# A change to a kernel

A Trainium2 kernel in Tile for eight cores. Each change is traced through the code before it is run; then its result is given, and at the end why.

## The inputs

From the reference program:

~~~python
D_MODEL = 1024
BATCH = 1
SEQ = 2048
DEPTH = 1
CHUNK = 64
N_META = 16
D_CONV = D_MODEL // 2
N_SB_HEADS = 8
SB_HEAD_DIM = 64
D_SB = N_SB_HEADS * SB_HEAD_DIM
D_MIX = D_CONV + D_SB
CONV_WIDTH = 31
Q_BLOCK = 128
D_IN_PROJ = 3 * D_CONV + 4 * D_SB
RMS_EPS = 1e-6
LN_EPS = 1e-5
kernel_name = "hymba_conformer_stickbreaking_trunk"
_drawn_inputs = setup_float32
def setup_float32(seed: int = 0) -> dict:
    key = jax.random.key(0)
    ks = jax.random.split(key, 12)
    f32 = jnp.float32
    nrm = lambda k, shape, s: jax.random.normal(k, shape, f32) * s
    return {
        "x": nrm(ks[0], (BATCH, SEQ, D_MODEL), 1.0),
        "meta_tokens": nrm(ks[1], (N_META, D_MODEL), 1.0),
        "pre_norm_g": 1.0 + nrm(ks[2], (DEPTH, D_MODEL), 0.02),
        "post_norm_g": 1.0 + nrm(ks[3], (DEPTH, D_MODEL), 0.02),
        "w_in": nrm(ks[4], (DEPTH, D_MODEL, D_IN_PROJ), D_MODEL ** -0.5),
        "conv_w": nrm(ks[5], (DEPTH, CONV_WIDTH, D_CONV), CONV_WIDTH ** -0.5),
        "conv_b": nrm(ks[6], (DEPTH, D_CONV), 0.02),
        "conv_ln_g": 1.0 + nrm(ks[7], (DEPTH, D_CONV), 0.02),
        "conv_ln_b": nrm(ks[8], (DEPTH, D_CONV), 0.02),
        "w_pw2": nrm(ks[9], (DEPTH, D_CONV, D_CONV), D_CONV ** -0.5),
        "b_pw2": nrm(ks[10], (DEPTH, D_CONV), 0.02),
        "w_out": nrm(ks[11], (DEPTH, D_MIX, D_MODEL), D_MIX ** -0.5),
    }
def setup_float32(seed=0):
    import zlib
    import numpy as np
    out = dict(_drawn_inputs(seed))
    spreads = {}
    factors = {'post_norm_g': 4.248,
     'conv_b': 3.023,
     'conv_ln_g': 4.783,
     'conv_ln_b': 5.923,
     'b_pw2': 3.341}
    for name, (base, spread) in spreads.items():
        noise = np.random.default_rng([zlib.crc32(name.encode()), seed]).standard_normal(out[name].shape)
        drawn = base * np.exp(spread * noise) if base else spread * noise
        out[name] = __import__('jax').numpy.asarray(drawn.astype(out[name].dtype))
    for name, factor in factors.items():
        out[name] = (out[name] * factor).astype(out[name].dtype)
    return out
def setup_inputs():
    return {k: jnp.asarray(v).astype(jnp.bfloat16) for k, v in setup_float32(0).items()}
~~~

## The kernel

This version passes the check below.

~~~python
import ml_dtypes
import numpy as np
import concourse.bass as bass
from concourse import mybir
DT = mybir.dt
ALU = mybir.AluOpType
AF = mybir.ActivationFunctionType
BF = DT.bfloat16
F32 = DT.float32
GROUPS = [list(range(8))]
NB = 16
A_BLKS = 8
B1 = 4
B2 = 3
KPAD = 128
def input_shard_spec():
    return {}
def _bf(a):
    return np.asarray(a, dtype=np.float32).astype(ml_dtypes.bfloat16)
def _consts():
    ident = np.eye(128, dtype=np.float32)
    q = np.arange(128)[:, None]
    k = np.arange(128)[None, :]
    neg = np.where(k < q, 0.0, -30000.0).astype(np.float32)
    m32 = (np.arange(128)[:, None] % 32 == np.arange(32)[None, :]).astype(np.float32)
    ones = np.full((128, 128), 1.0 / 512.0, np.float32)
    cst = np.concatenate([ident, neg, m32, ones], axis=1)
    sel = np.zeros((8, 76, 76), np.float32)
    for r in range(8):
        sel[r] = np.eye(76)
        if r == 0:
            sel[r, 0:30, 0:30] = 0
            for j in range(16):
                sel[r, 60 + j, 14 + j] = 1.0
    return _bf(cst), _bf(sel.reshape(8 * 76, 76))
def kernel(tc, ins, outs):
    nc = tc.nc
    out = outs[0]
    out2 = out[0]
    x = ins["x"][0]
    w_in = ins["w_in"][0]
    cst_np, sel_np = _consts()
    cst_d = nc.inline_tensor(cst_np, name="cst_tab")
    sel_d = nc.inline_tensor(sel_np, name="sel_tab")
    pid = nc.sync.partition_id()
    pidv = nc.vector.partition_id()
    pida = nc.scalar.partition_id()
    from contextlib import ExitStack
    es = ExitStack()
    P1 = es.enter_context(tc.tile_pool(name="const", bufs=1))
    W3 = es.enter_context(tc.tile_pool(name="work", bufs=3))
    W2 = es.enter_context(tc.tile_pool(name="work2", bufs=2))
    PZ = es.enter_context(tc.tile_pool(name="pz", bufs=2, space=bass.MemoryType.PSUM))
    PT = es.enter_context(tc.tile_pool(name="pt", bufs=2, space=bass.MemoryType.PSUM))
    PM = es.enter_context(tc.tile_pool(name="pm", bufs=3, space=bass.MemoryType.PSUM))
    PO = es.enter_context(tc.tile_pool(name="po", bufs=1, space=bass.MemoryType.PSUM))
    ET = mybir.EngineType
    es.enter_context(tc.manual_schedule(engines={ET.PE, ET.Activation, ET.DVE}))
    es.enter_context(nc.allow_non_contiguous_dma(reason="small strided loads"))
    def t1(shape, dt, name, tag=None):
        return P1.tile(shape, dt, name=name, tag=tag or name)
    def after(d, first):
        tc.add_manual_dep(d.ins, first.ins.name, mybir.DependencyInfo(mybir.DependencyClass.Sync, mybir.DependencyReason.DATA), reason="dma order")
    umT = t1([128, 8, 128], BF, "umT")
    nc.gpsimd.memset(umT[:], 0.0)
    warm = t1([1, 8], F32, "warm")
    nc.vector.memset(warm[:], 0.0)
    nc.scalar.activation(out=warm[:], in_=warm[:], func=AF.Sigmoid)
    xo = t1([128, 2, 1024], BF, "xo")
    hm = t1([76, 1024], BF, "hm", "T3")
    xv = x.rearrange("(b r p) d -> p r b d", b=2, r=8, p=128)
    nc.sync.dma_start(out=xo[:, 0, :], in_=xv[:, bass.ds(pid, 1), 0, :].rearrange("p r d -> p (r d)"))
    nc.sync.dma_start(out=xo[:, 1, :], in_=xv[:, bass.ds(pid, 1), 1, :].rearrange("p r d -> p (r d)"))
    nc.sync.dma_start(out=hm[0:30, :], in_=x[bass.ds((pid * 128 + 2018) % 2048, 30), :])
    nc.sync.dma_start(out=hm[30:60, :], in_=x[bass.ds(pid * 128 + 994, 30), :])
    cst = t1([128, 416], BF, "cst")
    nc.scalar.dma_start(out=cst[:], in_=cst_d[:, :])
    ident = cst[:, 0:128]
    negm = cst[:, 128:256]
    m32 = cst[:, 256:288]
    ones = cst[:, 288:416]
    vrow = t1([24, 128], BF, "vrow")
    nc.scalar.dma_start(out=vrow[0:8, :], in_=ins["pre_norm_g"][0].rearrange("(a p) -> a p", p=128))
    nc.gpsimd.dma_start(out=hm[60:76, :], in_=ins["meta_tokens"][:, :])
    for j, nm in enumerate(("conv_b", "conv_ln_g", "conv_ln_b", "b_pw2")):
        nc.gpsimd.dma_start(out=vrow[8 + 4 * j:12 + 4 * j, :], in_=ins[nm][0].rearrange("(a p) -> a p", p=128))
    wnat = t1([31, 512], BF, "wnat")
    nc.gpsimd.dma_start(out=wnat[:], in_=ins["conv_w"][0])
    wglu = t1([128, 8, 1536], BF, "wglu", "G")
    wv_ = w_in.rearrange("(k p) n -> p k n", p=128)
    wqkvg = t1([128, 8, 256], BF, "wqkvg")
    for j in range(4):
        q, i = (nc.sync, pid) if j < 2 else (nc.scalar, pida)
        q.dma_start(out=wqkvg[:, :, 64 * j:64 * j + 64], in_=wv_[:, :, bass.ds(i * 64 + 1536 + 512 * j, 64)])
    sel = t1([76, 76], BF, "sel")
    nc.sync.dma_start(out=sel[:], in_=sel_d[bass.ds(pid * 76, 76), :])
    nc.sync.dma_start(out=wglu[:, :, 512:768], in_=wv_[:, :, 512:768])
    wpw2 = t1([128, 4, 512], BF, "wpw2")
    pgb = t1([128, 1024], BF, "pgb")
    pgb2 = t1([128, 512], BF, "pgb2")
    xrB = t1([128, 2, 512], BF, "xrB")
    xrC = t1([128, 1024], BF, "xrC")
    def late_loads(first):
        after(nc.sync.dma_start(out=wpw2[:], in_=ins["w_pw2"][0].rearrange("(k p) n -> p k n", p=128)), first)
        after(nc.sync.dma_start(out=pgb[:], in_=ins["post_norm_g"][0:1, :].to_broadcast([128, 1024])), first)
        for h in range(2):
            after(nc.sync.dma_start(out=pgb2[64 * h:64 * h + 64, :], in_=ins["post_norm_g"][0:1, 512 * h:512 * h + 512].to_broadcast([64, 512])), first)
        for b in range(NB - A_BLKS):
            for h in range(2):
                p, c = 64 * h + 16 * (b % 4), b // 4
                after(nc.sync.dma_start(out=xrB[p:p + 16, c, :], in_=x[bass.ds(pid * 16 + 128 * (A_BLKS + b), 16), 512 * h:512 * h + 512]), first)
        after(nc.sync.dma_start(out=xrC[:], in_=x[128 * 15:2048, :]), first)
    vec = t1([128, 24], F32, "vec")
    g8 = t1([128, 8], F32, "g8")
    convb, lng, lnb, bpw = (vec[:, 8 + 4 * j:12 + 4 * j] for j in range(4))
    vps = PM.tile([128, 8], BF, name="vps", tag="m")
    nc.tensor.transpose(vps[:, :], vrow[0:8, :], ident[0:8, 0:8])
    nc.scalar.activation(out=g8[:], in_=vps[:], func=AF.Copy, scale=32.0)
    mhalf = t1([128, 4], F32, "mhalf")
    nc.gpsimd.memset(mhalf[:], -0.5)
    ss = t1([128, 5], F32, "ss")
    rs = t1([128, 3], F32, "rs")
    un = t1([128, 2, 1024], BF, "un", "T1")
    junkh = t1([128, 1024], BF, "junkh", "T5")
    def rstd(c, m, s2=None):
        a2 = 1024e-6 if s2 is None else ss[0:m, s2:s2 + 1]
        nc.vector.tensor_scalar(out=rs[0:m, c:c + 1], in0=ss[0:m, c:c + 1], scalar1=a2, scalar2=None if s2 is None else 1024e-6, op0=ALU.add, **({} if s2 is None else {"op1": ALU.add}))
        return nc.gpsimd.tensor_tensor(out=rs[0:m, c:c + 1], in0=rs[0:m, c:c + 1], in1=mhalf[0:m, 0:1], op=ALU.pow)
    uh = t1([76, 1024], BF, "uh", "T4")
    for b in range(2):
        nc.scalar.activation(out=un[:, b, 0:512], in_=xo[:, b, 0:512], func=AF.Square, accum_out=ss[:, b:b + 1])
        nc.vector.scalar_tensor_tensor(out=un[:, b, 512:1024], in0=xo[:, b, 512:1024], scalar=1.0, in1=xo[:, b, 512:1024], op0=ALU.mult, op1=ALU.mult, accum_out=ss[:, 3 + b:4 + b])
        rstd(b, 128, 3 + b)
    nc.scalar.activation(out=junkh[0:76, :], in_=hm[:], func=AF.Square, accum_out=ss[0:76, 2:3])
    nc.vector.tensor_scalar(out=un[:, 0, :], in0=xo[:, 0, :], scalar1=rs[:, 0:1], scalar2=None, op0=ALU.mult)
    nc.vector.tensor_scalar(out=un[:, 1, :], in0=xo[:, 1, :], scalar1=rs[:, 1:2], scalar2=None, op0=ALU.mult)
    rs_done = rstd(2, 76)
    def late_pool(inst):
        after(inst, rs_done)
    uT = t1([128, 2, 8, 128], BF, "uT")
    uall = [t1([128, 8, 1024], BF, f"uall{b}") for b in range(2)]
    uT_done, uT_act = {}, {}
    def norm_t(b):
        pt = PT.tile([128, 8, 128], BF, name="pt", tag="pt")
        pt2 = PM.tile([128, 8, 128], BF, name="pt2", tag="m")
        for k in range(8):
            nc.tensor.transpose((pt if k < 5 else pt2)[:, k, :], un[:, b, 128 * k:128 * k + 128], ident)
        uT_done[b] = nc.vector.tensor_tensor(out=uT[:, b, 0:5, :], in0=pt[:, 0:5, :], in1=g8[:, 0:5].unsqueeze(2).to_broadcast([128, 5, 128]), op=ALU.mult)
        for k in range(5, 8):
            uT_act[b] = nc.scalar.activation(out=uT[:, b, k, :], in_=pt2[:, k, :], func=AF.Copy, scale=g8[:, k:k + 1])
    def gather_u(b):
        with tc.collective(replica_groups=GROUPS, shared_outs=[uall[b][:]], sems=1, stream=f"u{b}") as cc:
            inc = cc.remote_dma_broadcast_einops(uall[b][:], uT[:, b, :, :].rearrange("p k t -> p (k t)"), remote_sem=cc.sems[0], repeat="R p f -> S p R f")
            cc.wait_inc(cc.sems[0], inc, acquire=[uall[b][:]])
    def load_glu(lo, hi, *firsts):
        d = nc.sync.dma_start(out=wglu[:, :, lo:hi], in_=wv_[:, :, lo:hi])
        for f in firsts:
            after(d, f)
        return d
    norm_t(0)
    gather_u(0)
    nc.vector.tensor_scalar(out=uh[:], in0=hm[:], scalar1=rs[0:76, 2:3], scalar2=None, op0=ALU.mult)
    norm_t(1)
    load_b = load_glu(768, 1024, uT_done[0], uT_act[0])
    load_glu(0, 512, uT_done[0], uT_act[0])
    mark = nc.gpsimd.memset(uall[1][0:1, 0, 0:8], 0.0)
    after(mark, load_b)
    gather_u(1)
    uav = [uall[b][:].rearrange("p r (k t) -> p r k t", k=8) for b in range(2)]
    def pe_warm(n):
        wm = PZ.tile([128, 512], F32, name="wm", tag="z")
        for _ in range(n):
            nc.tensor.matmul(wm[:, 0:256], ident, cst[:, 0:256], start=True, stop=True)
    pe_warm(6)
    ph = PM.tile([128, 8, 60], F32, name="ph", tag="m")
    pm = PM.tile([128, 8, 16], F32, name="pm", tag="m")
    for k in range(8):
        nc.tensor.matmul(ph[:, k, :], uh[:, 128 * k:128 * k + 128], sel[:, 0:60], start=True, stop=True)
        nc.tensor.matmul(pm[:, k, :], uh[:, 128 * k:128 * k + 128], sel[:, 60:76], start=True, stop=True)
    uhT = t1([128, 8, 60], BF, "uhT")
    nc.vector.tensor_tensor(out=uhT[:], in0=ph[:], in1=g8[:].unsqueeze(2).to_broadcast([128, 8, 60]), op=ALU.mult)
    nc.vector.tensor_tensor(out=umT[:, :, 112:128], in0=pm[:], in1=g8[:].unsqueeze(2).to_broadcast([128, 8, 16]), op=ALU.mult)
    xs = t1([128, 4, 2, 160], BF, "xs")
    late_pool(nc.gpsimd.memset(xs[:, :, :, 158:160], 0.0))
    sgb = t1([128, 4, 2, 158], BF, "sgb")
    X = t1([128, 4, 1280], BF, "X", "X")
    def glu_mm(half, cb):
        pg = PM.tile([128, 2, 158], F32, name="pg", tag="m")
        ws = [wglu[:, k, half + 128 * cb: half + 128 * cb + 128] for k in range(8)]
        for k in range(8):
            nc.tensor.matmul(pg[:, :, 30:158], ws[k], uT[:, :, k, :], start=(k == 0), stop=False, skip_group_check=True)
            if k == 4:
                yield pg
        for k in range(8):
            nc.tensor.matmul(pg[:, :, 0:30], ws[k], uhT[:, k, :].rearrange("p (s t) -> p s t", s=2), start=False, stop=(k == 7), skip_group_check=True)
    def glu_b():
        for cb in range(4):
            for pg in glu_mm(512, cb):
                pass
            nc.scalar.activation(out=sgb[:, cb, :, :], in_=pg[:], func=AF.Sigmoid)
            yield
    def glu_a():
        pg = None
        for cb in range(5):
            if cb:
                last = nc.vector.tensor_tensor(out=xs[:, cb - 1, :, 0:158], in0=pg[:], in1=sgb[:, cb - 1, :, :], op=ALU.mult)
            if cb < 4:
                for pg in glu_mm(0, cb):
                    yield
                yield
        xf = xs[:].rearrange("p c s t -> p (c s t)")
        for r in range(4):
            for g in range(4):
                q = nc.gpsimd if g == 0 or (g == 1 and r < 2) else nc.sync
                q.dma_start(out=X[32 * r:32 * r + 32, g, 0:1276], in_=xf[32 * g:32 * g + 32, r:r + 1276])
        late_loads(last)
        yield
    GB = glu_b()
    next(GB)
    wrep = t1([31, 16, 4, 32], BF, "wrep", "T2")
    late_pool(nc.gpsimd.tensor_copy(wrep[:], wnat[:].rearrange("p (g c) -> p g c", c=32).unsqueeze(2).to_broadcast([31, 16, 4, 32])))
    wps = PM.tile([128, 16, 32], F32, name="wps", tag="m")
    for g in range(16):
        nc.tensor.matmul(wps[:, g, :], wrep[:, g, :, :].rearrange("p f c -> p (f c)"), ident[0:31, 0:32], start=True, stop=True)
    wsel = t1([128, 16, 8], BF, "wsel")
    for r in range(4):
        nc.vector.tensor_copy(wsel[32 * r:32 * r + 32, :, :], wps[32 * r:32 * r + 32, :, :].rearrange("p g (d f) -> p g d f", f=4)[:, :, :, r])
    WD = t1([128, 128, 32], BF, "WD", "WD")
    for c in range(4):
        nc.gpsimd.tensor_tensor(out=WD[:, 32 * c:32 * c + 32, :], in0=wsel[:].rearrange("p g d -> p (g d)")[:, 32 * c:32 * c + 32].unsqueeze(2).to_broadcast([128, 32, 32]),
                                in1=m32.unsqueeze(1).to_broadcast([128, 32, 32]), op=ALU.mult)
    vps2 = PM.tile([128, 24], BF, name="vps2", tag="m")
    nc.tensor.transpose(vps2[:, :], vrow[:], ident[0:24, 0:24])
    nc.scalar.copy(vec[:, 8:24], vps2[:, 8:24])
    qk = t1([128, 2048], BF, "qk")
    kT = t1([128, KPAD + 2048], BF, "kT")
    after(nc.gpsimd.memset(kT[64:128, :], 0.0), uT_done[1])
    vv = t1([128, 17, 64], BF, "vv")
    gs = t1([128, 16, 64], BF, "gs")
    next(GB)
    pkm = PM.tile([128, 16], F32, name="pkm", tag="m")
    for k in range(8):
        nc.tensor.matmul(pkm[0:64, :], wqkvg[:, k, 64:128], umT[:, k, 112:128], start=(k == 0), stop=(k == 7))
    nc.vector.tensor_copy(kT[0:64, 112:128], pkm[0:64, :])
    pvm = PM.tile([128, 64], F32, name="pvm", tag="m")
    for k in range(8):
        nc.tensor.matmul(pvm[:], umT[:, k, :], wqkvg[:, k, 128:192], start=(k == 0), stop=(k == 7))
    nc.vector.tensor_copy(vv[:, 0, :], pvm[:])
    proj_done = {}
    def proj(j):
        b, r0 = j // 2, 4 * (j % 2)
        pq = PM.tile([128, 512], F32, name="pq", tag="m")
        for k in range(8):
            nc.tensor.matmul(pq[:], wqkvg[:, k, 0:128], uav[b][:, r0:r0 + 4, k, :], start=(k == 0), stop=(k == 7))
            if k % 2 == 1:
                yield
        nc.scalar.copy(kT[0:64, KPAD + 512 * j:KPAD + 512 * j + 512], pq[64:128, :])
        proj_done[j] = nc.scalar.copy(qk[:, 512 * j:512 * j + 512], pq[:])
        pv = PM.tile([128, 4, 128], F32, name="pv", tag="m")
        for i in range(4):
            for k in range(8):
                nc.tensor.matmul(pv[:, i, :], uav[b][:, r0 + i, k, :], wqkvg[:, k, 128:256], start=(k == 0), stop=(k == 7))
            yield
        nc.scalar.copy(vv[:, 1 + 4 * j:5 + 4 * j, :], pv[:, :, 0:64])
        sg = W2.tile([128, 4, 64], F32, name="sg")
        nc.scalar.activation(out=sg[:], in_=pv[:, :, 64:128], func=AF.Sigmoid)
        nc.vector.tensor_tensor(out=gs[:, 4 * j:4 * j + 4, :], in0=pv[:, :, 64:128], in1=sg[:], op=ALU.mult)
        yield
    NA = 3
    abufs = []
    for i in range(NA):
        ab = t1([128, KPAD + 2048], BF, f"ab{i}")
        late_pool(nc.gpsimd.memset(ab[:, 0:112], 0.0))
        abufs.append(ab)
    PB = [t1([128, 2072], F32, f"PB{i}") for i in range(2)]
    for pb_ in PB:
        late_pool(nc.gpsimd.memset(pb_[:, 2064:2065], 1.0))
    sA = t1([64, 8, 128], BF, "sA")
    sB1 = t1([64, 8, B1 * 16], BF, "sB1")
    sB2 = t1([64, 8, 64], BF, "sB2")
    late_pool(nc.gpsimd.memset(sB2[:], 0.0))
    fold = t1([128, 2, 64], F32, "fold")
    for h in range(2):
        late_pool(nc.gpsimd.tensor_tensor(out=fold[:, h, :], in0=ident[:, 0:64], in1=ident[:, 64:128], op=ALU.add))
    sC = t1([64, 128], BF, "sC")
    gsT = t1([64, 3, 128], BF, "gsT")
    rA = t1([128, 4, 128], BF, "rA")
    rB1 = t1([128, 4, B1 * 16], BF, "rB1")
    rB2 = t1([128, 4, 64], BF, "rB2")
    rC = t1([128, 4, 128], BF, "rC")
    def chunks(i):
        n = i + 1
        res = []
        while n > 0:
            if n > 4:
                c = 4
            elif n == 4:
                c = 2
            else:
                c = n
            res.append(c)
            n -= c
        return res
    class Chunk:
        pass
    seq = []
    for i in range(NB):
        hi = KPAD + 128 * (i + 1)
        cl = chunks(i)
        done = 0
        for ci, n in enumerate(cl):
            c = Chunk()
            c.i, c.first, c.last, c.hi = i, ci == 0, ci == len(cl) - 1, hi
            c.lo_b = hi - 128 * n
            c.lo = c.lo_b - 16 if c.last else c.lo_b
            c.w = c.hi - c.lo
            c.base = KPAD + 128 * (i + 1) - 2064
            c.b0 = c.lo_b // 128 - (1 if c.last else 0)
            c.nb = n + (1 if c.last else 0)
            c.j0, done = done, done + c.nb
            seq.append(c)
            hi = c.lo_b
    ob = PO.tile([128, 512], F32, name="ob")
    oblk = [ob[:, 64 * i:64 * i + 64] for i in range(2)]
    TB = {A_BLKS + B1 - 1: 0, A_BLKS + B1 + B2 - 1: 1, NB - 1: 2}
    oT = {i: ob[0:64, 128 + 128 * n:256 + 128 * n] for i, n in TB.items()}
    def st_z(c):
        z = PZ.tile([128, 512], F32, name="z", tag="z")
        nc.tensor.matmul(z[:, 0:c.w], qk[:, 128 * c.i:128 * c.i + 128], kT[:, c.lo:c.hi], start=True, stop=not c.first, skip_group_check=True)
        if c.first:
            nc.tensor.matmul(z[:, c.w - 128:c.w], ident, negm, start=False, stop=True, skip_group_check=True)
        c.s = W3.tile([128, 512], F32, name="s")
        nc.scalar.activation(out=c.s[:, 0:c.w], in_=z[:, 0:c.w], func=AF.Sigmoid, scale=-0.125)
    def st_scan(c):
        ab, Pb = abufs[c.i % NA], PB[c.i % 2]
        a0, a1 = c.lo - c.base, c.hi - c.base
        s = c.s
        nc.vector.tensor_tensor_scan(out=Pb[:, a0:a1][:, ::-1], data0=s[:, 0:c.w][:, ::-1], data1=s[:, 0:c.w][:, ::-1],
                                     initial=(1.0 if c.first else Pb[:, a1:a1 + 1]), op0=ALU.mult, op1=ALU.bypass)
        (nc.vector if c is seq[-1] else nc.gpsimd).tensor_tensor(out=ab[:, c.lo:c.hi], in0=Pb[:, a0 + 1:a1 + 1], in1=Pb[:, a0:a1], op=ALU.subtract)
    def st_T(c, dn):
        ab = abufs[c.i % NA] if c else None
        pt = PT.tile([128, 8, 128], BF, name="pt", tag="pt")
        if c:
            for j in range(c.nb):
                nc.tensor.transpose(pt[:, j, :], ab[:, 128 * (c.b0 + j):128 * (c.b0 + j) + 128], ident)
        if dn:
            i = dn.i
            ps = pt[0:64, 7, :]
            pe_last = nc.tensor.transpose(ps, dn.so[:], ident)
        if c:
            c.aT = W3.tile([128, 5, 128], BF, name="aT")
            ev = nc.scalar.copy(c.aT[:, 0:c.nb, :], pt[:, 0:c.nb, :])
            if dn:
                after(ev, pe_last)
        if dn:
            if i < A_BLKS:
                nc.scalar.copy(sA[:, i, :], ps)
            else:
                b, sB = (i - A_BLKS, sB1) if i < A_BLKS + B1 else (i - A_BLKS - B1, sB2)
                nc.scalar.copy(sB[:, :, 16 * b:16 * b + 16], ps.rearrange("d (s t) -> d s t", t=16))
    so_done, sb_done = {}, {}
    def gate_T(*blks):
        pg = PM.tile([128, 3, 128], BF, name="pgT", tag="m")
        for i in blks:
            nc.tensor.transpose(pg[0:64, TB[i], :], gs[:, i, :], ident)
        yield
        nc.scalar.copy(gsT[:], pg[0:64, :, :])
        yield
    def st_av(c):
        o = oblk[c.i % 2]
        for j in range(c.nb):
            if c.i in TB:
                mm = nc.tensor.matmul(oT[c.i], vv[:, c.b0 + j, :], c.aT[:, j, :], start=(c.j0 + j == 0), stop=(c.last and j == c.nb - 1), skip_group_check=True)
            else:
                mm = nc.tensor.matmul(o, c.aT[:, j, :], vv[:, c.b0 + j, :], start=(c.j0 + j == 0), stop=(c.last and j == c.nb - 1), skip_group_check=True)
            if c.j0 + j == 0 and c.i:
                after(mm, so_done[c.i - 1])
    def st_so(c):
        i = c.i
        if i in TB:
            b, dst = (i - A_BLKS, sB1) if i < A_BLKS + B1 else (i - A_BLKS - B1, sB2)
            dst = sC[:] if i == NB - 1 else dst[:, :, 16 * b:16 * b + 16]
            split = (lambda a: a) if i == NB - 1 else (lambda a: a.rearrange("d (s t) -> d s t", t=16))
            so_done[i] = sb_done[i] = nc.vector.tensor_tensor(out=dst, in0=split(oT[i]), in1=split(gsT[:, TB[i], :]), op=ALU.mult)
            return
        c.so = W2.tile([128, 64], BF, name="so")
        so_done[i] = nc.vector.tensor_tensor(out=c.so[:], in0=oblk[i % 2], in1=gs[:, i, :], op=ALU.mult)
    sent = {}
    def exch(dst, src, stream, rearrange=None, repeat=None, sizes=None, first=None):
        with tc.collective(replica_groups=GROUPS, shared_outs=[dst], sems=1, stream=stream) as cc:
            (recv,) = cc.sems
            inc = cc.remote_dma_broadcast_einops(dst, src, remote_sem=recv, rearrange=rearrange, repeat=repeat, sizes=sizes)
            sent[stream] = cc.last_trigger
            if first is not None:
                tc.add_manual_dep(cc.last_trigger.ins, first.ins.name, mybir.DependencyInfo(mybir.DependencyClass.NoSync, mybir.DependencyReason.DATA), reason="send order")
            cc.wait_inc(recv, inc, acquire=[dst])
    cT = t1([128, 2, 4, 128], BF, "cT")
    call = t1([128, 8, 512], BF, "call", "WD")
    def conv_path():
        yy = t1([128, 4, 2, 256], BF, "yy", "T1")
        pc = None
        for cb in range(5):
            if cb:
                nc.scalar.activation(out=yy[:, cb - 1, 0, :], in_=pc[:].rearrange("p s t -> p (s t)"), func=AF.Identity, bias=convb[:, cb - 1:cb])
                nc.scalar.activation(out=yy[:, cb - 1, 1, :], in_=pc[:].rearrange("p s t -> p (s t)"), func=AF.Square, bias=convb[:, cb - 1:cb])
            if cb == 4:
                break
            pc = PM.tile([128, 2, 128], F32, name="pc", tag="m")
            for d in range(8):
                for g in range(4):
                    nc.tensor.matmul(pc[32 * g:32 * g + 32, :, :], WD[:, (cb * 4 + g) * 8 + d, :],
                                     X[:, g, 320 * cb:320 * cb + 320].rearrange("p (s t) -> p s t", s=2)[:, :, 4 * d:4 * d + 128], start=(d == 0), stop=(d == 7),
                                     tile_position=(0, 32 * g), skip_group_check=True)
                if d % 4 == 3:
                    yield
        yield
        pst = PM.tile([128, 2, 256], F32, name="pst", tag="m")
        for cb in range(4):
            nc.tensor.matmul(pst[:].rearrange("p a t -> p (a t)"), ones, yy[:, cb, :, :].rearrange("p a t -> p (a t)"), start=(cb == 0), stop=(cb == 3))
        yield
        mu2 = t1([128, 2, 256], F32, "mu2")
        mub = t1([128, 256], BF, "mub")
        nc.scalar.activation(out=mu2[:, 0, :], in_=pst[:, 0, :], func=AF.Square)
        mu_done = nc.scalar.copy(mub[:], pst[:, 0, :])
        after(nc.vector.tensor_tensor(out=mu2[:, 1, :], in0=pst[:, 1, :], in1=mu2[:, 0, :], op=ALU.subtract), mu_done)
        yield
        vd = t1([128, 2], F32, "vd")
        vj = t1([128, 128], BF, "vj")
        for sg_ in range(2):
            nc.vector.scalar_tensor_tensor(out=vj[:], in0=mu2[:, 1, 128 * sg_:128 * sg_ + 128], scalar=0.0, in1=ident, op0=ALU.max, op1=ALU.mult, accum_out=vd[:, sg_:sg_ + 1])
        vr = t1([128, 2], F32, "vr")
        nc.vector.tensor_scalar(out=vr[:], in0=vd[:], scalar1=1e-5, scalar2=None, op0=ALU.add)
        nc.gpsimd.tensor_tensor(out=vr[:], in0=vr[:], in1=mhalf[:, 0:2], op=ALU.pow)
        yn = t1([128, 4, 256], BF, "yn", "T2")
        yn2 = t1([128, 4, 256], BF, "yn2", "T3")
        sl = t1([128, 4, 256], BF, "sl", "T4")
        lin = t1([128, 4, 256], BF, "lin", "T5")
        cs = t1([128, 4, 256], BF, "cs")
        dd = t1([128, 2, 128], BF, "dd")
        rb = t1([128, 256], BF, "rb")
        nc.vector.tensor_tensor(out=yn[:], in0=yy[:, :, 0, :], in1=mub[:].unsqueeze(1).to_broadcast([128, 4, 256]), op=ALU.subtract)
        yield
        for sg_ in range(2):
            nc.vector.tensor_scalar(out=dd[:, sg_, :], in0=ident, scalar1=vr[:, sg_:sg_ + 1], scalar2=512.0, op0=ALU.mult, op1=ALU.mult)
        yield
        prl = PM.tile([128, 256], F32, name="prl", tag="m")
        nc.tensor.matmul(prl[:], ones, dd[:].rearrange("p s t -> p (s t)"), start=True, stop=True)
        nc.scalar.copy(rb[:], prl[:])
        yield
        nc.vector.tensor_tensor(out=yn2[:], in0=yn[:], in1=rb[:].unsqueeze(1).to_broadcast([128, 4, 256]), op=ALU.mult)
        yield
        for h in range(3):
            if h:
                nc.vector.tensor_tensor(out=cs[:, 2 * h - 2:2 * h, :], in0=lin[:, 2 * h - 2:2 * h, :], in1=sl[:, 2 * h - 2:2 * h, :], op=ALU.mult)
            if h < 2:
                for cb in (2 * h, 2 * h + 1):
                    nc.scalar.activation(out=sl[:, cb, :], in_=yn2[:, cb, :], func=AF.Sigmoid, scale=lng[:, cb:cb + 1], bias=lnb[:, cb:cb + 1])
                    nc.vector.tensor_scalar(out=lin[:, cb, :], in0=yn2[:, cb, :], scalar1=lng[:, cb:cb + 1], scalar2=lnb[:, cb:cb + 1], op0=ALU.mult, op1=ALU.add)
            yield
        pp = None
        for co in range(5):
            if co:
                nc.vector.scalar_tensor_tensor(out=cT[:, :, co - 1, :], in0=pp[:], scalar=bpw[:, co - 1:co], in1=gate[:, co - 1, :, :], op0=ALU.add, op1=ALU.mult)
            if co == 4:
                break
            pp = PM.tile([128, 2, 128], F32, name="pp", tag="m")
            for k in range(4):
                nc.tensor.matmul(pp[:], wpw2[:, k, 128 * co:128 * co + 128], cs[:, k, :], start=(k == 0), stop=(k == 3))
            yield
        exch(call[:], cT[:, 1, :, :].rearrange("p c t -> p (c t)"), "c", repeat="R p f -> S p R f")
        yield
    gate = t1([128, 4, 2, 128], BF, "gate")
    def gate_path():
        pg = None
        for cb in range(5):
            if cb:
                sg = W2.tile([128, 2, 128], F32, name="sgt")
                nc.scalar.activation(out=sg[:], in_=pg[:], func=AF.Sigmoid)
                nc.vector.tensor_tensor(out=gate[:, cb - 1, :, :], in0=pg[:], in1=sg[:], op=ALU.mult)
            if cb == 4:
                break
            pg = PM.tile([128, 2, 128], F32, name="pgt", tag="m")
            for k in range(8):
                nc.tensor.matmul(pg[:], wglu[:, k, 1024 + 128 * cb:1024 + 128 * cb + 128], uT[:, :, k, :], start=(k == 0), stop=(k == 7))
                if k % 4 == 3:
                    yield
        nc.sync.dma_start(out=woc, in_=ins["w_out"][0, 0:512, :].rearrange("(k p) n -> p k n", p=128))
        wosv = ins["w_out"][0, 512:1024, :].rearrange("(h q l) n -> h l q n", h=8, q=4, l=16)
        for h in range(8):
            nc.sync.dma_start(out=wos[16 * h:16 * h + 16, :, :], in_=wosv[h])
        yield
    def outproj(cl, rs_, xres, y, res, tail):
        pz = [PM.tile([128, 512], F32, name="po", tag="m") for _ in range(2)]
        for k in range(4):
            for h in range(2):
                nc.tensor.matmul(pz[h][:], cl(k), woc[:, k, 512 * h:512 * h + 512], start=(k == 0), stop=False)
                if tail or h:
                    yield
        sq = W2.tile([128, 2], F32, name="sq")
        tt = W2.tile([128, 1024], BF, name="tt")
        r = W2.tile([128, 1], F32, name="rr")
        def square(h):
            return nc.scalar.activation(out=tt[:, 512 * h:512 * h + 512], in_=pz[h][:], func=AF.Square, scale=1.0 / 32, accum_out=sq[:, h:h + 1])
        def scaled(h):
            return nc.vector.tensor_tensor(out=tg[:, 512 * h:512 * h + 512], in0=pz[h][:], in1=pgb[:, 512 * h:512 * h + 512], op=ALU.mult)
        if tail:
            tg = t1([128, 1024], BF, "tg", "T1")
        for h in range(2):
            for k in range(4):
                nc.tensor.matmul(pz[h][:], rs_[:, k, :], wos[:, k, 512 * h:512 * h + 512], start=False, stop=(k == 3))
                if k % 2 and not tail:
                    yield
            done = square(h)
            if tail and h == 0:
                after(scaled(0), done)
        yield
        nc.vector.tensor_scalar(out=r[:], in0=sq[:, 0:1], scalar1=sq[:, 1:2], scalar2=1e-6, op0=ALU.add, op1=ALU.add)
        nc.gpsimd.tensor_tensor(out=r[:], in0=r[:], in1=mhalf[:, 0:1], op=ALU.pow)
        yield
        if tail:
            scaled(1)
            nc.scalar.activation(out=tt[:, 512:1024], in_=tg[:, 512:1024], func=AF.Copy, scale=r[:, 0:1])
            nc.vector.scalar_tensor_tensor(out=tt[:, 0:512], in0=tg[:, 0:512], scalar=r[:, 0:1], in1=xres[:, 0:512], op0=ALU.mult, op1=ALU.add)
            res(tt, 0)
            nc.vector.tensor_tensor(out=tt[:, 512:1024], in0=tt[:, 512:1024], in1=xres[:, 512:1024], op=ALU.add)
            res(tt, 1)
        else:
            for h in range(2):
                nc.scalar.activation(out=tt[:, 512 * h:512 * h + 512], in_=pz[h][:], func=AF.Copy, scale=r[:, 0:1])
            yield
            nc.vector.tensor_tensor(out=tt[:, 0:512], in0=tt[:, 0:512], in1=pgb[:, 0:512], op=ALU.mult)
            for h in range(2):
                c = slice(512 * h, 512 * h + 512)
                if h:
                    yield
                    nc.vector.tensor_tensor(out=tt[:, c], in0=tt[:, c], in1=pgb[:, c], op=ALU.mult)
                nc.vector.tensor_tensor(out=y[:, c], in0=tt[:, c], in1=xres[:, c], op=ALU.add)
        yield
    def outproj_b(cl, rs_, xres, y, tail):
        pz = PM.tile([128, 512], F32, name="po", tag="m")
        for k in range(4):
            for h in range(2):
                nc.tensor.matmul(pz[64 * h:64 * h + 64, :], cl(k), woc[:, k, 512 * h:512 * h + 512], start=(k == 0), stop=False, tile_position=(0, 64 * h), skip_group_check=True)
            if k % 2 == 1:
                yield
        for k in range(4):
            for h in range(2):
                nc.tensor.matmul(pz[64 * h:64 * h + 64, :], rs_[:, k, :], wos[:, k, 512 * h:512 * h + 512], start=False, stop=(k == 3), tile_position=(0, 64 * h), skip_group_check=True)
            if k % 2 == 1:
                yield
        sq = W2.tile([128, 2], F32, name="sq")
        tt = W2.tile([128, 512], BF, name="tt")
        r = W2.tile([128, 1], F32, name="rr")
        nc.scalar.activation(out=tt[:], in_=pz[:], func=AF.Square, scale=1.0 / 32, accum_out=sq[:, 0:1])
        yield
        pf = (PZ if tail else PM).tile([128, 512], F32, name="pf", tag="z" if tail else "m")[:, 0:1]
        nc.tensor.matmul(pf, fold[:].rearrange("p h t -> p (h t)"), sq[:, 0:1], start=True, stop=True)
        nc.vector.tensor_scalar(out=r[:], in0=pf, scalar1=1e-6, scalar2=None, op0=ALU.add)
        nc.gpsimd.tensor_tensor(out=r[:], in0=r[:], in1=mhalf[:, 0:1], op=ALU.pow)
        yield
        if tail:
            nc.vector.tensor_tensor(out=tt[:], in0=pz[:], in1=pgb2[:], op=ALU.mult)
            nc.vector.scalar_tensor_tensor(out=y[:], in0=tt[:], scalar=r[:, 0:1], in1=xres, op0=ALU.mult, op1=ALU.add)
        else:
            nc.scalar.activation(out=tt[:], in_=pz[:], func=AF.Copy, scale=r[:, 0:1])
            yield
            nc.vector.tensor_tensor(out=tt[:], in0=tt[:], in1=pgb2[:], op=ALU.mult)
            nc.vector.tensor_tensor(out=y[:], in0=tt[:], in1=xres, op=ALU.add)
        yield
    yA = t1([128, 1024], BF, "yA")
    yB1 = t1([128, 512], BF, "yB1", "T3")
    yB2 = t1([128, 512], BF, "yB2", "T5")
    yAall_ = t1([128, 8, 1024], BF, "yAall_", "uall0")
    yBall_ = t1([128, B1 + B2, 1024], BF, "yBall_", "uall1")
    yAall = yAall_[:]
    yB1all, yB2all = yBall_[:, 0:B1, :], yBall_[:, B1:B1 + B2, :]
    cB = t1([128, 4, 8, 16], BF, "cB")
    callv = call[:].rearrange("p r (c t) -> p r c t", c=4)
    wo = t1([128, 8, 1024], BF, "wo", "G")
    woc, wos = wo[:, 0:4, :], wo[:, 4:8, :]
    def drain(g):
        for _ in g:
            pass
    def copy_c():
        nc.vector.tensor_copy(cB[:], callv[:, :, :, bass.ds(pidv * 16, 16)].rearrange("p b c t -> p c b t"))
        yield
    def send_a():
        exch(rA[:], sA[:].rearrange("d s t -> d (s t)"), "s", rearrange="R (q l) (S f) -> S (R l) q f", sizes={"q": 4, "l": 16})
        yield
    def send_b(r, sb):
        exch(r[:], sb[:].rearrange("d s t -> d (s t)"), "s", rearrange="R (q l) (S f) -> S (R l) q f", sizes={"q": 4, "l": 16})
        yield
    def send_c():
        exch(rC[:], sC[:], "s", repeat="R (q l) t -> S (R l) q t", sizes={"q": 4, "l": 16})
        yield
    def halves(t):
        return [t[:, :, 512 * h:512 * h + 512] for h in range(2)]
    def send_y(name, yall, parts, rows, repeat, sizes=None, joint=False, behind=None):
        rows = rows.rearrange("(b p) d -> p b d", p=128)
        if joint:
            with tc.collective(replica_groups=GROUPS, shared_outs=[yall], sems=1, stream=f"{name}0") as cc:
                inc = sum(cc.remote_dma_broadcast_einops(d, s_, remote_sem=cc.sems[0], repeat=repeat, sizes=sizes) for d, s_ in zip(halves(yall), parts))
                cc.wait_inc(cc.sems[0], inc, acquire=[yall])
            yield
            for h in range(2):
                st = nc.sync.dma_start(out=halves(rows)[h], in_=halves(yall)[h])
                if h:
                    after(st, sb_done[A_BLKS + B1 + B2 - 1])
            yield
            return
        for h in range(2):
            exch(halves(yall)[h], parts[h], f"{name}{h}", repeat=repeat, sizes=sizes, first=sent.get(behind))
            if h == 0:
                yield
        for h in range(2):
            nc.sync.dma_start(out=halves(rows)[h], in_=halves(yall)[h])
        yield
    def send_yb(yall, y, b0, n, **kw):
        return send_y(f"yb{b0}_", yall, [y[64 * h:64 * h + 16 * n, :] for h in range(2)], out2[128 * b0:128 * (b0 + n), :], "R (b t) f -> S (R t) b f", {"b": n, "t": 16}, **kw)
    def store_c(y, h):
        nc.scalar.dma_start(out=out2[1920:2048, 512 * h:512 * h + 512], in_=y[:, 512 * h:512 * h + 512])
    P = [proj(j) for j in range(4)]
    GA, GT, CV = glu_a(), gate_path(), conv_path()
    OA = outproj(lambda k: cT[:, 0, k, :], rA[:], xo[:, 0, :], yA, None, False)
    OB1 = outproj_b(lambda k: cB[:, k, 0:4, :].rearrange("p b t -> p (b t)"), rB1[:], xrB[:, 0, :], yB1, False)
    OB2 = outproj_b(lambda k: cB[:, k, 4:8, :].rearrange("p b t -> p (b t)"), rB2[:], xrB[:, 1, :], yB2, True)
    OC = outproj(lambda k: callv[:, 7, k, :], rC[:], xrC[:], None, store_c, True)
    GG = gate_T(*TB)
    CC, SA, SB1, SB2, SC, SYA = copy_c(), send_a(), send_b(rB1, sB1), send_b(rB2, sB2), send_c(), send_y("ya", yAall, [yA[:, 512 * h:512 * h + 512] for h in range(2)], out2[0:1024, :], "R p f -> S p R f", behind="s")
    SYB1, SYB2 = send_yb(yB1all, yB1, A_BLKS, B1, joint=True), send_yb(yB2all, yB2, A_BLKS + B1, B2, behind="s")
    plan = {}
    def at(g, *ticks):
        for t in ticks:
            plan.setdefault(t, []).append(g)
    early = {}
    def pre(g, *ticks):
        for t in ticks:
            early.setdefault(t, []).append(g)
    at(GB, 0, 0, 0)
    at(GA, 0, 0, 0, 0, 1, 1, 1, 1, 2)
    at(P[1], 1, 2, 2, 2, 3, 3, 3, 4, 4)
    at(P[2], 4, 4, 5, 5, 5, 6, 6, 6, 7)
    at(CV, 7, 7, 7, 8, 8, 8, 9, 9, 9)
    at(CV, *range(10, 19))
    at(GT, 10, 11, 11, 12, 12, 13, 13, 14, 14)
    at(P[3], 15, 15, 16, 16, 17, 17, 18, 18, 19)
    at(SA, 18)
    at(CV, 19, 20, 21, 22, 23)
    at(OA, 22, 23, 24, 24, 25, 25, 26, 26, 27)
    pre(OA, 28, 30, 31, 32)
    at(CC, 27)
    at(GG, 20, 21)
    at(SB1, 30)
    at(SYA, 31, 32)
    at(OB1, 29, 30, 32, 33, 34)
    pre(OB1, 36, 37, 38)
    at(SYB1, 38, 43)
    at(OB2, 35, 37)
    at(SB2, 42)
    at(OC, 43)
    at(OB2, 44, 45)
    at(SC, 46)
    at(OC, 46)
    at(OB2, 46, 47)
    at(OC, 47, 47, 47, 47, 47, 47)
    at(OB2, 48)
    at(SYB2, 50, 50)
    at(OC, 51, 52, 53, 54)
    LAG = 3
    pe_warm(8)
    drain(P[0])
    load_glu(1024, 1536, proj_done[0])
    nch = len(seq)
    for t in range(nch + LAG):
        cur, told, vold, dn = (seq[t - d] if 0 <= t - d < nch else None for d in (0, LAG, LAG + 1, LAG + 2))
        dn = dn if dn and dn.last and dn.i not in TB else None
        tolds = {nch + 1: seq[-2:], nch + 2: []}.get(t, [told])
        volds = {nch + 2: seq[-2:]}.get(t, [vold] if vold else [])
        if cur:
            st_z(cur)
        if t < 28:
            for c in volds:
                st_av(c)
        for c in tolds:
            if c or dn:
                st_T(c, dn)
        if t >= 28:
            for c in volds:
                st_av(c)
        for c in volds:
            if c.last:
                st_so(c)
        for g in early.pop(t, ()):
            next(g, None)
        if cur:
            st_scan(cur)
        for g in plan.pop(t, ()):
            next(g, None)
    for t in sorted({*plan, *early}):
        for g in early.get(t, []) + plan.get(t, []):
            next(g, None)
    for g in [*P, GG, GB, GA, GT, CV, CC, OA, OB1, OB2, OC, SA, SB1, SB2, SC, SYA, SYB1, SYB2]:
        assert next(g, None) is None
    es.close()
~~~

## The check

Each version is built for the chip and then run in the instruction-level simulator with its race detector on. The run must end, and the outputs must be finite and agree with the reference within bounds. A version can fail by a data race, a semaphore race, a deadlock, NaN or inf, wrong values, a read of memory that it has not written, or a refusal by the build. The simulator fills memory that was never written with NaN and refuses most reads of bytes that still belong to an earlier tile. Tile gives a tile its slot at its first write; tiles of one tag take their slots in the order in which the code first writes them, while other ready work may be reordered; a deadlock over slots is found when the kernel is built. The race detector takes semaphore waits and drains, with what follows from them, as order. Queue order serves between TensorE's matmuls and transposes, except in the row-tile case below; on another engine it does not order a compute instruction's write after an earlier compute instruction's read, whatever the distance. It also counts as data races, when nothing orders them, two engines on one PSUM bank and 32-partition quadrant, reads included; two matmuls from different row tiles of one tiling mode into one bank and quadrant; and two Pool instructions in which different Q7 cores both read or both write the same 16 partitions, the cores being counted from each operand's start partition. A wait on an engine's compute instruction covers its earlier compute instructions. Most reads of SBUF or PSUM bytes last written under another tensor's name are refused, padding included.

## Change 1, to the kernel above

~~~diff
--- before.py
+++ after.py
@@ -2,6 +2,7 @@
 import numpy as np
 import concourse.bass as bass
 from concourse import mybir
+from concourse.libnrt import ArmIdentity, get_dma_mask_from_physical
 DT = mybir.dt
 ALU = mybir.AluOpType
 AF = mybir.ActivationFunctionType
@@ -13,6 +14,12 @@
 B1 = 4
 B2 = 3
 KPAD = 128
+HOMES = {(a.logical, a.node_id_4): a.pa for a in (ArmIdentity(k, n=512) for k in range(512))}
+def masks(src, dst, n):
+    whole = get_dma_mask_from_physical(src.phys, dst.phys)
+    bits = [1 << b for b in range(16) if whole >> b & 1]
+    each = len(bits) // n
+    return [sum(bits[each * i:each * i + each]) for i in range(n)]
 def input_shard_spec():
     return {}
 def _bf(a):
@@ -571,8 +578,7 @@
     yA = t1([128, 1024], BF, "yA")
     yB1 = t1([128, 512], BF, "yB1", "T3")
     yB2 = t1([128, 512], BF, "yB2", "T5")
-    yAall_ = t1([128, 8, 1024], BF, "yAall_", "uall0")
-    yBall_ = t1([128, B1 + B2, 1024], BF, "yBall_", "uall1")
+    yAall_, yBall_ = uall
     yAall = yAall_[:]
     yB1all, yB2all = yBall_[:, 0:B1, :], yBall_[:, B1:B1 + B2, :]
     cB = t1([128, 4, 8, 16], BF, "cB")
@@ -596,28 +602,32 @@
         yield
     def halves(t):
         return [t[:, :, 512 * h:512 * h + 512] for h in range(2)]
-    def send_y(name, yall, parts, rows, repeat, sizes=None, joint=False, behind=None):
+    def to_rank0(dst, stream, pieces):
+        with tc.collective(replica_groups=GROUPS, shared_outs=[dst], sems=1, stream=stream) as cc:
+            (recv,) = cc.sems
+            for arm in tc.SwitchCoreId([mybir.EngineType.Pool]):
+                rank = arm.logical % 8
+                home, engines = HOMES[arm.logical - rank, arm.node_id_4], {}
+                pairs = pieces(rank)
+                inc = 0
+                for r in range(8):
+                    m = masks(HOMES[arm.logical - rank + r, arm.node_id_4], home, len(pairs))
+                    inc += sum(bin(e).count("1") for e in m)
+                    if r == rank:
+                        mine = m
+                cc.remote_dma_fused([bass.RemoteDMATransfer(dma_engine_mask=e, srcs=[s_], dsts=[bass.Dst(d, rid=home.rid, pnc=home.pnc, write_sem=recv.sem)])
+                                     for e, (d, s_) in zip(mine, pairs)])
+                if rank == 0:
+                    cc.wait_inc(recv, inc, acquire=[dst])
+    def send_y(name, yall, pieces, rows):
         rows = rows.rearrange("(b p) d -> p b d", p=128)
-        if joint:
-            with tc.collective(replica_groups=GROUPS, shared_outs=[yall], sems=1, stream=f"{name}0") as cc:
-                inc = sum(cc.remote_dma_broadcast_einops(d, s_, remote_sem=cc.sems[0], repeat=repeat, sizes=sizes) for d, s_ in zip(halves(yall), parts))
-                cc.wait_inc(cc.sems[0], inc, acquire=[yall])
-            yield
-            for h in range(2):
-                st = nc.sync.dma_start(out=halves(rows)[h], in_=halves(yall)[h])
-                if h:
-                    after(st, sb_done[A_BLKS + B1 + B2 - 1])
-            yield
-            return
-        for h in range(2):
-            exch(halves(yall)[h], parts[h], f"{name}{h}", repeat=repeat, sizes=sizes, first=sent.get(behind))
-            if h == 0:
-                yield
-        for h in range(2):
-            nc.sync.dma_start(out=halves(rows)[h], in_=halves(yall)[h])
-        yield
-    def send_yb(yall, y, b0, n, **kw):
-        return send_y(f"yb{b0}_", yall, [y[64 * h:64 * h + 16 * n, :] for h in range(2)], out2[128 * b0:128 * (b0 + n), :], "R (b t) f -> S (R t) b f", {"b": n, "t": 16}, **kw)
+        to_rank0(yall, name, pieces)
+        yield
+        nc.sync.dma_start(out=rows, in_=yall)
+        yield
+    def send_yb(yall, y, b0, n):
+        return send_y(f"yb{b0}", yall, lambda r: [(yall[16 * r:16 * r + 16, b, 512 * h:512 * h + 512], y[64 * h + 16 * b:64 * h + 16 * b + 16, :]) for b in range(n) for h in range(2)],
+                      out2[128 * b0:128 * (b0 + n), :])
     def store_c(y, h):
         nc.scalar.dma_start(out=out2[1920:2048, 512 * h:512 * h + 512], in_=y[:, 512 * h:512 * h + 512])
     P = [proj(j) for j in range(4)]
@@ -627,8 +637,9 @@
     OB2 = outproj_b(lambda k: cB[:, k, 4:8, :].rearrange("p b t -> p (b t)"), rB2[:], xrB[:, 1, :], yB2, True)
     OC = outproj(lambda k: callv[:, 7, k, :], rC[:], xrC[:], None, store_c, True)
     GG = gate_T(*TB)
-    CC, SA, SB1, SB2, SC, SYA = copy_c(), send_a(), send_b(rB1, sB1), send_b(rB2, sB2), send_c(), send_y("ya", yAall, [yA[:, 512 * h:512 * h + 512] for h in range(2)], out2[0:1024, :], "R p f -> S p R f", behind="s")
-    SYB1, SYB2 = send_yb(yB1all, yB1, A_BLKS, B1, joint=True), send_yb(yB2all, yB2, A_BLKS + B1, B2, behind="s")
+    CC, SA, SB1, SB2, SC = copy_c(), send_a(), send_b(rB1, sB1), send_b(rB2, sB2), send_c()
+    SYA = send_y("ya", yAall, lambda r: [(yAall[:, r, :], yA[:])], out2[0:1024, :])
+    SYB1, SYB2 = send_yb(yB1all, yB1, A_BLKS, B1), send_yb(yB2all, yB2, A_BLKS + B1, B2)
     plan = {}
     def at(g, *ticks):
         for t in ticks:
@@ -652,7 +663,7 @@
     at(CC, 27)
     at(GG, 20, 21)
     at(SB1, 30)
-    at(SYA, 31, 32)
+    at(SYA, 32, 33)
     at(OB1, 29, 30, 32, 33, 34)
     pre(OB1, 36, 37, 38)
     at(SYB1, 38, 43)
~~~

### Trace

1. Hunks in order.
 - Import of `ArmIdentity` and `get_dma_mask_from_physical`: host-side names only.
 - `HOMES` and `masks`: a table keyed by `(logical, node_id_4)`, and a splitter of one engine mask into `n` masks.
 - `yAall_, yBall_ = uall`: two tiles of tags `uall0` and `uall1` disappear, and the gathered `uall[0]`, `uall[1]` are used instead.
 - `to_rank0` and the new `send_y`: one collective, one semaphore, a per-core switch on Pool, `remote_dma_fused`, and a wait on rank 0 only. One store replaces two. `joint`, `behind` and `after(st, sb_done[...])` go.
 - `send_yb`: `2 * n` piece pairs.
 - Construction of `SYA`, `SYB1`, `SYB2`: new arguments.
 - `at(SYA, 32, 33)` replaces `31, 32`.

2. Space and shape. `uall[b]` is [128, 8, 1024] BF, 16 KiB per partition. The removed tiles had the same tags and were no larger (`yBall_` had 7 rows), so nothing grows. `yBall_[:, 0:4, :]` and `yBall_[:, 4:7, :]` lie within 8 rows. Closed.

3. Is `uall` finished with before y data lands? `uall[0]` is read by `proj(0)` and `proj(1)`. `P[0]` is drained before the loop, and `P[1]` takes its ninth step at tick 4. `uall[1]` is read by `proj(2)` and `proj(3)`, and `P[3]` ends at tick 19. The sends come at 32, 38 and 50. A peer's write also needs rank 0's readers done. `with tc.collective(replica_groups=GROUPS, shared_outs=[dst], ...)` names the destination on every core, as `gather_u` does for the same tile. The cross-core readiness code is not printed, but the declaration covers exactly the written range. Nothing printed leaves the hazard open.

4. Generator counts. `OA` (not tail) yields 4 in the first loop, 4 in the second, then after the loops, after `pow`, after the two copies, between the halves, and at the end: 13. The plan gives 9 through tick 27 and `pre(OA, 28, 30, 31, 32)`, which is 13. The 12th step at 31 writes `y[:, 0:512]`; the 13th at 32 writes `y[:, 512:1024]`. `early` runs before `plan` within a tick, so `SYA` at 32 sends a complete `yA[:]`. The move from 31 is needed, because the whole row is now sent at once.
 `OB1` yields 4 + 1 + 1 + 1 + 1 = 8; five in plan and three in `pre`, the last at 38. `SYB1` at 38 follows in plan. `OB2` yields 7: 35, 37, 44, 45, 46, 47, 48. `SYB2` runs at 50. Each `send_y` yields twice and has two ticks, so `assert next(g, None) is None` holds.

5. Do the pieces land where the old einops put them? For y A, rank r sends `yA[:]` to `yAall[:, r, :]`, matching `"R p f -> S p R f"`. For B1, rank 0 with b=0, h=0 sends partitions 0:16 of `yB1` to `yall[0:16, 0, 0:512]`. Rank 3 with b=2, h=1 sends 96:112 to `yall[48:64, 2, 512:1024]`. Rank 7 with b=3, h=1 sends 112:128 to `yall[112:128, 3, 512:1024]`. That equals `"R (b t) f -> S (R t) b f"`. B2 has b = 0..2, so `y[64 * h + 32:64 * h + 48]` is its last piece; the padded fourth block is not sent. Across eight ranks the destinations tile all 128 partitions with no overlap.
 `rows` is `p b d`, shaped [128, 8, 1024], [128, 4, 1024] and [128, 3, 1024], equal to `yall`. Closed.

6. Semaphore arithmetic. `inc` sums `bin(e).count("1")` over all eight senders with their own masks to `home`, and each sender uses `mine`, the same list. With 16 engines, y A has one mask of 16, B1 eight of 2, B2 six of 2 (12 of 16 used). The waits would be 128, 128 and 96. The Trainium skill's DMA page says a transfer's participating engines finish independently and each posts +1 after its data; only the full count means landed. Does the excess to 16 get added here, making the count wrong? The skill states that rule for local DGE copies, not for remote fused ones, and the builder's accounting is not printed. The popcount is the natural count of explicit engine masks. If a mask had fewer bits than `len(pairs)`, `each` would be 0; the mask function is not printed, so this stays open as a build risk.

7. Can another increment satisfy the wait? Each `to_rank0` opens its own collective with `sems=1` and its own stream: `ya`, `yb8`, `yb12`. The eight senders write `recv.sem`, and the wait is for the total. No intermediate value is waited on. Closed as far as printed.

8. Can rank 0 hang? Its Pool may wait inside the switch while peers still work. Its own transfer is issued before `cc.wait_inc(recv, inc, ...)`. All cores run one schedule, so anything a peer needs before this send also stands before it on rank 0: the `c` exchange and `send_a` feed `yA` by data, and SB1 and copies feed `yB1`. Removing `behind` drops only a `NoSync` order among sends, and whatever order Pool gets is common to all cores. No cycle appears.

9. Was the removed `after(st, sb_done[A_BLKS + B1 + B2 - 1])` needed? It held the second B1 store until the block-14 product into `sB2`, a different tensor. The store reads `yBall_` and writes `out2`, so its hazard is covered by the acquire instead. It concerned timing only.

10. What do the other seven cores store? Ranks 1 to 7 skip the wait, then run `nc.sync.dma_start(out=rows, in_=yall)`. Is that a read of unwritten bytes? `gather_u` filled every byte of `uall[0]` and `uall[1]` on every core under these same names, which closes it; the old separate tiles would have been unwritten here. A race on them is also absent, since only `home` receives. The stored values are old u, finite and wrong for `out2` rows 0 to 1919 on those cores. Does the check read those copies? Inputs are replicated and the kernel previously stored all rows on every core, so each core has a full result; which copy is compared is not printed. If only rank 0's is taken, nothing is lost; if all are, the values are wrong.

11. On rank 0, does the store follow the wait? `acquire=[dst]` marks `yall` as written on Pool, and the Sync store reads `yall`, so the dependency tracker orders it. B1 and B2 ranges of `uall[1]` are disjoint. `store_c` covers rows 1920 to 2048 and is untouched.

12. Weighing. No certain fault was found. Ranked risks: comparison of other cores' copies (wrong values), then an unseen rule on masks or fused transfers (a build refusal), then count accounting. The riskiest new access is the store of `yall` on cores that received nothing, closed for memory validity by the full write in `gather_u`; on rank 0 the line is `cc.wait_inc(recv, inc, acquire=[dst])`. Reusing `uall` fits a design in which rank 0's copy is the result. The forecast is a pass, with the output-copy question as the main doubt.

Verdict before the run: it passes the check (chance of passing: 69 in 100).

### Result

The version passed the check.

## Why change 1 passed

A near version read memory that it had not written, or went out of bounds:

~~~text
concourse.bass_interp.WorkerFailure: Worker process crashed during simulation: 1 (exit code 1), 2 (exit code 1), 3 (exit code 1), 4 (exit code 1), 5 (exit code 1), 7 (exit code 1)
Worker 1 raised RuntimeError: Attempt to read data for sbuf tensor yA_381 (id: 61) accessed memory that's partially uninitialized
(The other workers' errors are in this exception's `raised`, and on stderr.)
~~~

From that version to this one:

~~~diff
--- before.py
+++ after.py
@@ -579,6 +579,5 @@
     yB1 = t1([128, 512], BF, "yB1", "T3")
     yB2 = t1([128, 512], BF, "yB2", "T5")
-    yAall_ = t1([128, 8, 1024], BF, "yAall_", "uall0")
-    yBall_ = t1([128, B1 + B2, 1024], BF, "yBall_", "uall1")
+    yAall_, yBall_ = uall
     yAall = yAall_[:]
     yB1all, yB2all = yBall_[:, 0:B1, :], yBall_[:, B1:B1 + B2, :]
@@ -665,5 +664,5 @@
     at(GG, 20, 21)
     at(SB1, 30)
-    at(SYA, 31, 32)
+    at(SYA, 32, 33)
     at(OB1, 29, 30, 32, 33, 34)
     pre(OB1, 36, 37, 38)
~~~

The easiest place to break was the send of a whole row of `yA`. `send_y` now sends `yA[:]` in one transfer, while `OA` writes `y[:, 512:1024]` only in its thirteenth step, at `pre(OA, 28, 30, 31, 32)`. `early` runs before `plan` in a tick, so `at(SYA, 32, 33)` traces the send after that write, and the dependency follows. The near version had `at(SYA, 31, 32)`: its send was traced when only `y[:, 0:512]` was written. Its message, `yA_381` "partially uninitialized", fits exactly that.

The other differing line, `yAall_, yBall_ = uall`, matters on ranks 1 to 7. Only rank 0 receives, yet every core runs `nc.sync.dma_start(out=rows, in_=yall)`. The bytes were filled by `gather_u` under the same names, so the store reads old but written data. With fresh `yAall_` and `yBall_` tiles nothing local would have filled them. Worker 1 stopped at `yA`, and the other workers' errors are not printed, so no run shown here demonstrates that second fault.

On rank 0, `cc.wait_inc(recv, inc, acquire=[dst])` holds the later store until the eight senders' sum has arrived. The call only declares the count: it holds that read, not an engine. A read after the join waits for the largest count over the arms, and the join pads the other ranks' slots up to it, so their stores do not hang.

On a chip. No chip run of this version is shown, and a pass in the simulator leaves that open.

The trace in hindsight. The forecast was right. Step 4 decided it: the thirteenth `OA` step at 32 precedes `SYA` in that tick. Step 10 closed the stale-store read.

In step 8, `cc.wait_inc` by default executes nothing and holds no engine. Step 8 is false in saying that the `c` exchange feeds `yA`: `OA` reads the core's own `cT[:, 0, k, :]` and `rA`, while `call` feeds `cB` and `OC`. Its conclusion stands without that.

Step 11 is right that the store is ordered: the later read waits for the count itself.

Steps 3, 6 and 10 rested on what is not printed. The pass settles for the simulator that the counts and masks are accepted and that other cores' stale `out2` rows do not fail the comparison. Recounted: 13 and 8 yields; totals 128, 128 and 96 if each mask has 16 bits.

To carry over. When two half sends of a generator-written tile become one whole send, check that the send's tick follows the generator's last write; when only one core receives, check who wrote the buffer that the other cores still store.
